# A change to a kernel

A Trainium2 kernel in Tile for eight cores. Each change is traced through the code before it is run; then its result is given, and at the end why.

## The inputs

From the reference program:

~~~python
D_MODEL = 1024
BATCH = 1
SEQ = 1024
DEPTH = 1
GRID_W = 64
D_CONV = 512
CONV_WIDTH = 31
N_HEADS = 8
HEAD_DIM = 64
D_ATTN = N_HEADS * HEAD_DIM
WIN_H_MAX = 8
WIN_W = 16
N_EXPERTS = 64
TOP_K = 8
N_GROUPS = 8
TOPK_GROUPS = 4
D_EXPERT = 256
D_SHARED = 256
ROUTE_SCALE = 2.5
DISPATCH_BLOCK = 128
EPS = 1e-6
SPLITS = (D_CONV, 2 * D_CONV, 2 * D_CONV + D_ATTN, 2 * D_CONV + 2 * D_ATTN,
          2 * D_CONV + 3 * D_ATTN, 2 * D_CONV + 3 * D_ATTN + D_MODEL)
D_IN = 2 * D_CONV + 3 * D_ATTN + 2 * D_MODEL
kernel_name = 'hybrid_conformer_natten_moe_block'
_drawn_inputs = setup_float32
def setup_float32(seed: int = 0) -> dict:
    key = jax.random.key(0)
    ks = jax.random.split(key, 24)
    L = DEPTH
    f32 = jnp.float32
    def nrm(k, shape, scale):
        return jax.random.normal(k, shape, f32) * scale
    return {
        'x': nrm(ks[0], (BATCH, SEQ, D_MODEL), 1.0),
        'norm_mix_g': 1.0 + nrm(ks[1], (L, D_MODEL), 0.02),
        'w_in': nrm(ks[2], (L, D_MODEL, D_IN), D_MODEL ** -0.5),
        'q_norm_g': 1.0 + nrm(ks[3], (L, HEAD_DIM), 0.02),
        'k_norm_g': 1.0 + nrm(ks[4], (L, HEAD_DIM), 0.02),
        'rpb': nrm(ks[5], (L, N_HEADS, 2 * WIN_H_MAX - 1, 2 * WIN_W - 1), 0.5),
        'conv_dw_w': nrm(ks[6], (L, CONV_WIDTH, 1, D_CONV), CONV_WIDTH ** -0.5),
        'conv_dw_b': nrm(ks[7], (L, D_CONV), 0.02),
        'conv_ln_g': 1.0 + nrm(ks[8], (L, D_CONV), 0.02),
        'conv_ln_b': nrm(ks[9], (L, D_CONV), 0.02),
        'w_conv_out': nrm(ks[10], (L, D_CONV, D_MODEL), D_CONV ** -0.5),
        'w_attn_out': nrm(ks[11], (L, D_ATTN, D_MODEL), D_ATTN ** -0.5),
        'w_o': nrm(ks[12], (L, D_MODEL, D_MODEL), D_MODEL ** -0.5),
        'norm_ffn_g': 1.0 + nrm(ks[13], (L, D_MODEL), 0.02),
        'w_router': nrm(ks[14], (L, D_MODEL, N_EXPERTS), D_MODEL ** -0.5),
        'router_bias': nrm(ks[15], (L, N_EXPERTS), 0.01),
        'w_exp_gate': nrm(ks[16], (L, N_EXPERTS, D_MODEL, D_EXPERT), D_MODEL ** -0.5),
        'w_exp_up': nrm(ks[17], (L, N_EXPERTS, D_MODEL, D_EXPERT), D_MODEL ** -0.5),
        'w_exp_down': nrm(ks[18], (L, N_EXPERTS, D_EXPERT, D_MODEL), D_EXPERT ** -0.5),
        'w_sh_gate': nrm(ks[19], (L, D_MODEL, D_SHARED), D_MODEL ** -0.5),
        'w_sh_up': nrm(ks[20], (L, D_MODEL, D_SHARED), D_MODEL ** -0.5),
        'w_sh_down': nrm(ks[21], (L, D_SHARED, D_MODEL), D_SHARED ** -0.5),
    }
def setup_float32(seed=0):
    import zlib
    import numpy as np
    out = dict(_drawn_inputs(seed))
    spreads = {}
    factors = {'q_norm_g': 2.783, 'k_norm_g': 2.877}
    for name, (base, spread) in spreads.items():
        noise = np.random.default_rng([zlib.crc32(name.encode()), seed]).standard_normal(out[name].shape)
        drawn = base * np.exp(spread * noise) if base else spread * noise
        out[name] = __import__('jax').numpy.asarray(drawn.astype(out[name].dtype))
    for name, factor in factors.items():
        out[name] = (out[name] * factor).astype(out[name].dtype)
    return out
def setup_inputs():
    return {k: jnp.asarray(v).astype(jnp.bfloat16) for k, v in setup_float32(0).items()}
~~~

## The kernel

This version passes the check below. Parts that the changes do not touch are left out, as marked.

~~~python
import numpy as np
import ml_dtypes
from concourse import bass, mybir
from concourse.replica_groups import get_cc_xor_peer_info
BF = mybir.dt.bfloat16
F16 = mybir.dt.float16
F32 = mybir.dt.float32
ALU = mybir.AluOpType
ACTF = mybir.ActivationFunctionType
AX = mybir.AxisListType
EPS = 1e-6
BIG = 1e30
C8 = ("core_a", "core_b", "hbm")
GROUP = [list(range(8))]
CAP = 32
FULL = CAP
LAST = 5
def input_shard_spec():
    return {
        "x": (None, C8, None),
        "rpb": (None, C8, None, None),
        "conv_dw_w": (None, None, None, C8),
        "conv_dw_b": (None, C8),
    }
def kernel(tc, ins, outs):
# ... lines 26 to 28 left out
    mm = nc.tensor.matmul
    V, A, G = nc.vector, nc.scalar, nc.gpsimd
    def after(inst, earlier):
        tc.add_manual_dep(inst.ins, earlier.ins.name,
                          mybir.DependencyInfo(mybir.DependencyClass.Sync, mybir.DependencyReason.DATA), reason="order")
    flow = []
    DEPTH = 3
    def bulk(out, in_):
        i = ld(out=out, in_=in_)
        if len(flow) >= DEPTH:
            after(i, flow[-DEPTH])
        flow.append(i)
        return i
    def bulk_rows(dst, src, step=128):
        k = src.shape[0] // 128
        q = step // 128
        v = src.rearrange("(k p) f -> p k f", p=128)
        for i in range(0, k, q):
            bulk(dst[:, i:i + q], v[:, i:i + q])
    def hold(trigger):
        flow.extend([trigger] * DEPTH)
    def exchange(dst, src, stream, **pat):
        with tc.collective(replica_groups=GROUP, shared_outs=[dst], sems=1, stream=stream) as cc:
            inc = cc.remote_dma_broadcast_einops(dst, src, remote_sem=cc.sems[0], **pat)
            cc.wait_inc(cc.sems[0], inc, acquire=[dst])
            return cc.last_trigger
# ... lines 55 to 71 left out
    with tc.sbuf_pool(name="persist", bufs=1) as pp:
        psa_pool = tc.psum_pool(name="psa", bufs=1)
        ps = psa_pool.__enter__()
        def b1(shape, dt, name):
            return ps.tile(shape, dt, name=name, tag="b1", bufs=4)
        def b2(shape, dt, name):
            return ps.tile(shape, dt, name=name, tag="b2", bufs=2)
        xo = pp.tile([128, 1024], BF, name="xo")
        ld(out=xo[:], in_=ins["x"][0])
        gmb = pp.tile([128, 1024], BF, name="gmb")
        ld(out=gmb[:], in_=ins["norm_mix_g"][0:1, :].to_broadcast([128, 1024]))
        lda = nc.scalar.dma_start
        def const(arr, dt, name):
            t = pp.tile(list(arr.shape), dt, name=name)
            src = nc.inline_tensor(arr, name=name + "_c")
            lda(out=t[:], in_=src[:, :])
            return t
        c16 = const(np.concatenate([np.eye(128), np.tile(np.eye(64), (2, 1)), np.triu(np.ones((128, 128)), 1),
                                    np.tile(np.arange(1, CAP + 1), (128, 1))], 1).astype(f16np), F16, "c16")
        id16, i2, tri, iot = c16[:, 0:128], c16[:, 128:192], c16[:, 192:320], c16[:, 320:320 + CAP]
        pid = nc.sync.partition_id()
        ones = pp.tile([128, 128], F16, name="ones")
        G.memset(ones[:], 1.0)
        expo = pp.tile([128, 8], F32, name="expo")
        V.memset(expo[:], -0.5)
        wca = pp.tile([128, 8, 1024], BF, name="wca")
        wcv, wat = wca[:, 0:4], wca[:, 4:8]
        wo = pp.tile([128, 8, 1024], BF, name="wo")
        wsg = pp.tile([128, 8, 512], BF, name="wsg")
        wsd = pp.tile([128, 2, 1024], BF, name="wsd")
        wrt = pp.tile([128, 8, 64], BF, name="wrt")
        NPRE = 5
        weg = [pp.tile([128, 8, 512], BF, name=f"weg{e}") for e in range(NPRE)]
        wed = [pp.tile([128, 2, 1024], BF, name=f"wed{e}") for e in range(NPRE)]
        lnr = pp.tile([128, 2, 512], F16, name="lnr")
        gfb = pp.tile([128, 1024], BF, name="gfb")
        rbb = pp.tile([128, 64], BF, name="rbb")
        ctr = pp.tile([128, 8, 64], F16, name="ctr")
        atr = pp.tile([128, 8, 64], F16, name="atr")
        gr = pp.tile([128, 8, 256], F16, name="gr")
        z = pp.tile([128, 512], F16, name="z")
        zt = pp.tile([128, 512], F16, name="zt")
        zs = pp.tile([128, 512], F16, name="zs")
        cat = pp.tile([128, 8, 128], F16, name="cat")
        lnst = pp.tile([128, 16], F32, name="lnst")
        with tc.manual_schedule(engines={mybir.EngineType.PE, mybir.EngineType.DVE, mybir.EngineType.Activation}):
            with tc.sbuf_pool(name="p1", bufs=1) as p1:
                wi = p1.tile([128, 8, 576], BF, name="wi")
                win = ins["w_in"][0].rearrange("(k p) f -> p k f", p=128)
                def wcols(parts):
                    return [ld(out=wi[:, :, off:off + width], in_=win[:, :, bass.ds(pid * width + base, width)])
                            for off, base, width in parts]
# ... lines 124 to 131 left out
                braw = p1.tile([128, 14, 64], BF, name="braw")
                junk = p1.tile([128, 512], F16, name="junk")
                junkv = p1.tile([128, 512], BF, name="junkv")
                ss = p1.tile([128, 2], F32, name="ss")
                A.activation(junk[:], xo[:, 0:512], ACTF.Square, accum_out=ss[:, 0:1])
                dww = p1.tile([31, 2, 64], BF, name="dww")
# ... lines 138 to 141 left out
                rpd = nc.dram_tensor("rpd", [15, 160], BF)
# ... lines 143 to 146 left out
                V.tensor_tensor_reduce(out=junkv[:], in0=xo[:, 512:1024], in1=xo[:, 512:1024], scale=1.0, scalar=0.0,
                                       op0=ALU.mult, op1=ALU.add, accum_out=ss[:, 1:2])
                rs = p1.tile([128, 1], F32, name="rs")
                V.tensor_tensor(out=rs[:], in0=ss[:, 0:1], in1=ss[:, 1:2], op=ALU.add)
# ... lines 151 to 153 left out
                for i in range(2):
                    hx = p1.tile([128, 512], F16, name=f"hx{i}")
# ... lines 156 to 158 left out
                    for k in range(4):
                        nc.tensor.transpose(hps[:, k, :], hx[:, k * 128:(k + 1) * 128], id16)
                    hto = p1.tile([128, 512], F16, name=f"hto{i}")
                    A.copy(hto[:], hps[:].rearrange("p k t -> p (k t)"))
                    htos.append(hto)
                    hts.append(p1.tile([128, 8, 4, 128], F16, name=f"ht{i}"))
                hd = [t[:].rearrange("p r k t -> p r (k t)") for t in hts]
                with tc.collective(replica_groups=GROUP, shared_outs=hd, sems=2, stream="A") as cc:
# ... lines 167 to 173 left out
                def hcol(k, lo, hi):
                    return hts[k // 4][:, lo:hi, k % 4, :]
                flow.append(trig)
                flow.extend([trig] * (DEPTH - 1))
# ... lines 178 to 180 left out
                qg = p1.tile([64, 2], BF, name="qg")
                ld(out=qg[:, 0:1], in_=ins["q_norm_g"][0].unsqueeze(1))
                ld(out=qg[:, 1:2], in_=ins["k_norm_g"][0].unsqueeze(1))
                dwb0 = p1.tile([128, 1], BF, name="dwb0")
                for i in range(2):
                    ld(out=dwb0[i * 64:(i + 1) * 64, :], in_=ins["conv_dw_b"][0].unsqueeze(1))
                qgf = p1.tile([64, 1], F32, name="qgf")
                dwb = p1.tile([128, 1], F32, name="dwb")
                def warm(n, ptile):
                    for _ in range(n):
                        mm(ptile[:, 0:512], lhsT=id16, rhs=xo[:, 0:512], start=True, stop=True)
                warm(7, b2([128, 512], F32, "warm"))
                wps = b1([128, 31], F32, "wps")
                mm(wps[:], lhsT=dww[:].rearrange("p a b -> p (a b)"), rhs=idb[0:31, 0:31], start=True, stop=True)
                wtab = p1.tile([128, 17, 2], F16, name="wtab")
                V.memset(wtab[:], 0.0)
                for lo, p, j0, k0, n in ((0, 0, 1, 1, 15), (0, 1, 1, 0, 16), (64, 0, 0, 0, 16), (64, 1, 1, 1, 15)):
                    V.tensor_scalar(wtab[lo:lo + 64, j0:j0 + n, p], wps[lo:lo + 64, bass.ds(k0, n, step=2)], 0.5, None, op0=ALU.mult)
                diag = p1.tile([128, 17, 2, 64], F16, name="diag")
# ... lines 200 to 208 left out
                lnb = p1.tile([128, 2, 512], BF, name="lnb")
# ... lines 210 to 218 left out
                def expert_loads(g, d, first):
                    loads = []
                    for dst, name in ((g[:, :, 0:256], "w_exp_gate"), (g[:, :, 256:512], "w_exp_up")):
                        src = ins[name][0].rearrange("e (k p) f -> p e k f", p=128)
                        for k in (0, 4):
                            loads.append((dst[:, k:k + 4], src[:, bass.ds(first, 1), k:k + 4].rearrange("p e k f -> p (e k) f")))
                    src = ins["w_exp_down"][0].rearrange("e (k p) f -> p e k f", p=128)
                    for k in range(2):
                        loads.append((d[:, k:k + 1], src[:, bass.ds(first, 1), k:k + 1].rearrange("p e k f -> p (e k) f")))
                    return loads
                def load_expert(e):
                    for dst, src in expert_loads(weg[e], wed[e], pid * 8 + e):
                        bulk(dst, src)
                load_expert(0)
                qkf = p1.tile([128, 8, 128], F32, name="qkf")
                qn = p1.tile([128, 8, 128], F16, name="qn")
                vt = p1.tile([128, 8, 64], F16, name="vt")
                qT = p1.tile([64, 1024], F16, name="qT")
                kT = p1.tile([64, 1024], F16, name="kT")
                qss = p1.tile([128, 16], F32, name="qss")
                qrs = p1.tile([128, 16], F32, name="qrs")
                aps = [b2([128, 512], F32, f"aps{h}") for h in range(2)]
                qps = [b1([128, 2, 192], F32, f"qps{pr}") for pr in range(4)]
                for kh in range(2):
                    for h in range(2):
                        for k in range(kh * 4, kh * 4 + 4):
                            mm(aps[h][:], lhsT=wi[:, k, 192:320], rhs=hcol(k, h * 4, h * 4 + 4), start=k == 0, stop=k == 7)
                    for pr in range(4):
                        for i in range(2):
                            for k in range(kh * 4, kh * 4 + 4):
                                t = pr * 2 + i
                                mm(qps[pr][:, i, :], lhsT=hcol(k, t, t + 1), rhs=wi[:, k, 0:192],
                                   start=(k == 0 and i == 0), stop=(k == 7 and i == 1), skip_group_check=True)
                u = p1.tile([128, 528], F16, name="u")
                V.memset(u[:, 0:8], 0.0)
                V.memset(u[:, 520:528], 0.0)
                for h in range(2):
                    th = p1.tile([64, 512], F16, name="th", bufs=2)
# ... lines 257 to 261 left out
                jq = p1.tile([128, 64], F32, name="jq")
                for pr in range(4):
                    sl = slice(pr * 2, pr * 2 + 2)
                    A.copy(qkf[:, sl, :], qps[pr][:, :, 0:128])
                    A.copy(vt[:, sl, :], qps[pr][:, :, 128:192])
                    for i in range(4):
                        v64 = qkf[:, pr * 2 + i // 2, (i % 2) * 64:(i % 2) * 64 + 64]
                        V.tensor_tensor_reduce(out=jq[:], in0=v64, in1=v64, scale=1.0, scalar=0.0, op0=ALU.mult, op1=ALU.add,
                                               accum_out=qss[:, pr * 4 + i:pr * 4 + i + 1])
                    s4 = slice(pr * 4, pr * 4 + 4)
                    V.tensor_scalar(qss[:, s4], qss[:, s4], 1.0 / 64, EPS, op0=ALU.mult, op1=ALU.add)
                    G.tensor_tensor(out=qrs[:, s4], in0=qss[:, s4], in1=expo[:, 0:4], op=ALU.pow)
                def norm_qk(pr):
                    sl = slice(pr * 2, pr * 2 + 2)
                    V.tensor_tensor(out=qn[:, sl, :].rearrange("p a (b d) -> p (a b) d", d=64),
                                    in0=qkf[:, sl, :].rearrange("p a (b d) -> p (a b) d", d=64),
                                    in1=qrs[:, pr * 4:pr * 4 + 4].unsqueeze(2).to_broadcast([128, 4, 64]), op=ALU.mult)
                def transpose_qk(pr):
                    tps = b1([128, 2, 128], F16, "tps")
                    for i in range(2):
                        nc.tensor.transpose(tps[:, i, :], qn[:, pr * 2 + i, :], id16)
                    cl = slice(pr * 256, pr * 256 + 256)
                    A.activation(qT[:, cl], tps[0:64].rearrange("p a b -> p (a b)"), ACTF.Copy, scale=qgf[:])
                    V.tensor_copy(kT[:, cl], tps[64:128].rearrange("p a b -> p (a b)"))
                V.scalar_tensor_tensor(out=qgf[:], in0=qg[:, 0:1], scalar=-0.125, in1=qg[:, 1:2], op0=ALU.mult, op1=ALU.mult)
                V.tensor_copy(dwb[:], dwb0[:])
                bt = p1.tile([128, 14, 64], BF, name="bt")
                for hf in range(2):
                    fps = b1([128, 7, 64], F32, "fps")
                    mm(fps[:], lhsT=flt, rhs=braw[:, hf * 7:hf * 7 + 7, :], start=True, stop=True)
                    V.tensor_tensor(out=bt[:, hf * 7:hf * 7 + 7, :], in0=fps[:],
                                    in1=mask.unsqueeze(1).to_broadcast([128, 7, 64]), op=ALU.add)
                bi = p1.tile([128, 9, 64], BF, name="bi")
# ... lines 295 to 300 left out
                def conv(lo, hi):
                    for j in range(lo, hi):
                        mm(cps[:], lhsT=diag[:, j].rearrange("p q c -> p (q c)"), rhs=u[:, j:j + 512], start=j == 0, stop=j == 16)
                conv(0, 17)
                norm_qk(2)
# ... lines 306 to 308 left out
                oa = p1.tile([128, 8, 64], F16, name="oa")
                blk = {}
                def rows(b):
                    if b < 2:
                        return 0, 8, bt[:, 6 - 2 * b:14 - 2 * b, :]
                    if b < 6:
                        return 2 * b - 4, 9, bi[:]
                    return 8, 8, bt[:, 14 - 2 * b:22 - 2 * b, :]
                def att_scores(b):
                    r0, nr, bias = rows(b)
                    n = nr * 64
                    sps = b2([128, 1024], F32, "sps")
                    mm(sps[:, 0:512], lhsT=qT[:, b * 128:(b + 1) * 128], rhs=kT[:, r0 * 64:r0 * 64 + 512], start=True, stop=True)
                    if nr == 9:
                        mm(sps[:, 512:576], lhsT=qT[:, b * 128:(b + 1) * 128], rhs=kT[:, r0 * 64 + 512:r0 * 64 + 576], start=True, stop=True)
                    sm = p1.tile([128, 576], F32, name="sm", bufs=2)
                    mn = p1.tile([128, 1], F32, name="mn", bufs=2)
                    V.tensor_tensor_reduce(out=sm[:, 0:n], in0=sps[:, 0:n], in1=bias.rearrange("p a b -> p (a b)"), scale=1.0, scalar=3e38,
                                           op0=ALU.add, op1=ALU.min, accum_out=mn[:])
                    pe = p1.tile([128, 576], F16, name="pe", bufs=3)
                    sume = p1.tile([128, 1], F32, name="sume", bufs=3)
                    A.activation(pe[:, 0:n], sm[:, 0:n], ACTF.Exp, scale=-1.0, bias=mn[:], accum_out=sume[:])
                    blk[b] = (pe, sume)
                def att_transpose(b):
# ... lines 333 to 335 left out
                    for i in range(4):
                        nc.tensor.transpose(pps[:, i, :], pe[:, i * 128:(i + 1) * 128], id16)
                    if nr == 9:
                        nc.tensor.transpose(pps[0:64, 4, :], pe[:, 512:576], id16)
                    pT = p1.tile([128, 5, 128], F16, name="pT", bufs=2)
                    V.tensor_copy(pT[:, 0:4, :], pps[:, 0:4, :])
                    if nr == 9:
                        V.tensor_copy(pT[0:64, 4, :], pps[0:64, 4, :])
                    rec = p1.tile([128, 1], F32, name="rec", bufs=2)
                    V.reciprocal(rec[:], sume[:])
                    blk[b] = (pT, rec)
                def att_out(b):
                    r0, nr, _ = rows(b)
                    pT, rec = blk[b]
                    ops = b1([128, 64], F32, "ops")
                    for i in range(4):
                        mm(ops[:], lhsT=pT[:, i, :], rhs=vt[:, r0 // 2 + i, :], start=i == 0, stop=(i == 3 and nr == 8))
                    if nr == 9:
                        mm(ops[:], lhsT=pT[0:64, 4, :], rhs=vt[0:64, r0 // 2 + 4, :], start=False, stop=True)
                    A.activation(oa[:, b, :], ops[:], ACTF.Copy, scale=rec[:])
                gt = p1.tile([128, 8, 2, 128], F16, name="gt")
                gates = [(m, h, k) for m in range(2) for h in range(2) for k in range(8)]
                gtile = {}
                def gate_steps(n):
                    for m, h, k in gates[:n]:
                        if k == 0:
                            gtile[0] = b1([128, 512], F32, "gps")
                        gps = gtile[0]
                        mm(gps[:], lhsT=wi[:, k, 320 + m * 128:448 + m * 128], rhs=hcol(k, h * 4, h * 4 + 4),
                           start=k == 0, stop=k == 7)
                        if k == 7:
                            A.activation(gt[:, h * 4:(h + 1) * 4, m, :], gps[:].rearrange("p (a b) -> p a b", a=4), ACTF.Tanh, scale=0.5)
                    del gates[:n]
                cv = p1.tile([64, 1024], F16, name="cv")
# ... lines 370 to 376 left out
                for j in range(8):
                    nc.tensor.transpose(ctp[:, j, :], cv[:, j * 128:(j + 1) * 128], id16[0:64, 0:64])
                ct = p1.tile([128, 8, 64], F16, name="ct")
                V.tensor_copy(ct[:], ctp[:])
                exchange(ctr[:], ct[:], "A", rearrange="R p S f -> S p R f")
                att_scores(1)
                gate_steps(4)
                c2 = ctr[:].rearrange("p r f -> p (r f)")
                for b in range(8):
# ... lines 386 to 403 left out
                    if b == 5:
                        exchange(gr[:], gt[:].rearrange("p s m t -> p s (m t)"), "C", rearrange="R p S f -> S p R f")
                        p4 = b1([128, 4, 128], F16, "p4")
                        for k in range(4):
                            nc.tensor.transpose(p4[:, k, :], zs[:, k * 128:(k + 1) * 128], id16)
                        V.tensor_copy(cat[:, 0:4, :], p4[:])
                hold(exchange(atr[:], oa[:], "B", rearrange="R p S f -> S p R f"))
                for e in range(1, 3):
                    load_expert(e)
            with tc.sbuf_pool(name="p2", bufs=1, reuse_waits="tile") as p2:
                weg.append(p2.tile([128, 8, 512], BF, name="weg5"))
                wed.append(p2.tile([128, 2, 1024], BF, name="wed5"))
                for t in (wca, wo):
                    weg.append(t[:, 0:4].rearrange("p a (b f) -> p (a b) f", b=2))
                    wed.append(t[:, 4:6])
                ycs = []
                for hf in range(2):
                    yc = b1([128, 4, 128], F32, "yc")
                    for j in range(4):
                        c0 = (hf * 4 + j) * 128
                        for k in range(4):
                            mm(yc[:, j, :], lhsT=wcv[:, k, c0:c0 + 128], rhs=cat[:, k, :], start=k == 0, stop=k == 3)
                    ycs.append(yc)
                t1s = []
                for hf in range(2):
                    t1 = p2.tile([128, 4, 128], F16, name=f"t1{hf}")
# ... lines 430 to 433 left out
                for k in range(4):
                    nc.tensor.transpose(p5[:, k, :], a2[:, k * 128:(k + 1) * 128], id16)
                A.copy(cat[:, 4:8, :], p5[:])
                mT = p2.tile([128, 8, 128], F16, name="mT")
                for hf in range(2):
                    ya = b1([128, 4, 128], F32, "ya")
                    for j in range(4):
                        c0 = (hf * 4 + j) * 128
                        for k in range(4):
                            mm(ya[:, j, :], lhsT=wat[:, k, c0:c0 + 128], rhs=cat[:, 4 + k, :], start=k == 0, stop=k == 3)
                    t2 = p2.tile([128, 4, 128], F16, name="t2", bufs=2)
                    V.scalar_tensor_tensor(out=t2[:], in0=gr[:, hf * 4:hf * 4 + 4, 128:256], scalar=1.0, in1=ya[:], op0=ALU.add, op1=ALU.mult)
                    V.tensor_tensor(out=mT[:, hf * 4:hf * 4 + 4, :], in0=t1s[hf][:], in1=t2[:], op=ALU.add)
                i64f = p2.tile([128, 64], F32, name="i64f")
                G.iota(i64f[:], pattern=[[1, 64]], base=0, channel_multiplier=0, allow_small_or_imprecise_dtypes=True)
                rbh = p2.tile([128, 64], F32, name="rbh")
                V.tensor_scalar(rbh[:], rbb[:], 0.5, None, op0=ALU.add)
                x2 = p2.tile([128, 1024], F32, name="x2")
                x2g = p2.tile([128, 1024], F16, name="x2g")
                h2T = p2.tile([128, 8, 128], F16, name="h2T")
                xps = [b2([128, 512], F32, f"xps{n}") for n in range(2)]
                ss2 = p2.tile([128, 2], F32, name="ss2")
                junk2 = p2.tile([128, 512], F16, name="junk2")
                for n in range(2):
                    for j in range(8):
                        mm(xps[n][:], lhsT=mT[:, j, :], rhs=wo[:, j, n * 512:(n + 1) * 512], start=j == 0, stop=j == 7)
                for n in range(2):
                    hs = slice(n * 512, (n + 1) * 512)
                    V.scalar_tensor_tensor(out=x2[:, hs], in0=xps[n][:], scalar=0.5, in1=xo[:, hs], op0=ALU.mult, op1=ALU.add)
                    A.activation(junk2[:], x2[:, hs], ACTF.Square, scale=1.0 / 32, accum_out=ss2[:, n:n + 1])
                    V.tensor_tensor(out=x2g[:, hs], in0=x2[:, hs], in1=gfb[:, hs], op=ALU.mult)
                    h2p = b1([128, 4, 128], F16, "h2p")
                    for k in range(4):
                        nc.tensor.transpose(h2p[:, k, :], x2g[:, n * 512 + k * 128:n * 512 + (k + 1) * 128], id16)
                    A.activation(h2T[:, n * 4:n * 4 + 4], h2p[:], ACTF.Copy, scale=0.5)
                s1 = p2.tile([128, 1], F32, name="s1")
                V.tensor_scalar(s1[:], ss2[:, 0:1], ss2[:, 1:2], EPS, op0=ALU.add, op1=ALU.add)
                r2 = p2.tile([128, 1], F32, name="r2")
                G.tensor_tensor(out=r2[:], in0=s1[:], in1=expo[:, 0:1], op=ALU.pow)
                lps = b1([128, 64], F32, "lps")
                for k in range(8):
                    mm(lps[:], lhsT=h2T[:, k, :], rhs=wrt[:, k, :], start=k == 0, stop=k == 7)
                sc = p2.tile([128, 64], F32, name="sc")
                A.activation(sc[:], lps[:], ACTF.Tanh, scale=r2[:])
                wtile = b1([128, 512], F32, "warm2")
                warm(11, wtile)
                h2 = p2.tile([128, 1024], F16, name="h2")
                bs = p2.tile([128, 64], F32, name="bs")
                V.scalar_tensor_tensor(out=bs[:], in0=sc[:], scalar=0.5, in1=rbh[:], op0=ALU.mult, op1=ALU.add)
                m8 = p2.tile([128, 8, 8], F32, name="m8")
                for g in range(8):
                    V.max(out=m8[:, g, :], in_=bs[:, g * 8:(g + 1) * 8])
                gs = p2.tile([128, 8], F32, name="gs")
                V.tensor_tensor(out=gs[:], in0=m8[:, :, 0], in1=m8[:, :, 1], op=ALU.add)
                g8 = p2.tile([128, 8], F32, name="g8")
                V.max(out=g8[:], in_=gs[:])
                V.tensor_scalar(gs[:], gs[:], g8[:, 3:4], -BIG, op0=ALU.is_lt, op1=ALU.mult)
                V.tensor_tensor(out=bs[:].rearrange("p (g e) -> p g e", g=8), in0=bs[:].rearrange("p (g e) -> p g e", g=8),
                                in1=gs[:].unsqueeze(2).to_broadcast([128, 8, 8]), op=ALU.add)
                V.max(out=g8[:], in_=bs[:])
                sel = p2.tile([128, 64], F16, name="sel")
                V.tensor_scalar(sel[:], bs[:], g8[:, 7:8], None, op0=ALU.is_ge)
                V.tensor_scalar(h2[:], x2g[:], r2[:], None, op0=ALU.mult)
                pos = b1([128, 2, 64], F32, "pos")
                mm(pos[:, 0], lhsT=tri, rhs=sel[:], start=True, stop=True)
                mm(pos[:, 1], lhsT=ones[:], rhs=sel[:], start=True, stop=True)
                pm1 = p2.tile([128, 64], F16, name="pm1")
                V.scalar_tensor_tensor(out=pm1[:], in0=pos[:, 0], scalar=1.0, in1=sel[:], op0=ALU.add, op1=ALU.mult)
                cov = p2.tile([128, 64], F32, name="cov")
                over = p2.tile([128, 1], F32, name="over")
                overi = p2.tile([128, 1], mybir.dt.int32, name="overi")
                V.scalar_tensor_tensor(out=cov[:], in0=pos[:, 1], scalar=float(FULL), in1=ones[:, 0:64], op0=ALU.is_gt, op1=ALU.mult, accum_out=over[:])
                V.tensor_copy(overi[:, 0:1], over[:])
                psa_pool.__exit__(None, None, None)
                psb_pool = tc.psum_pool(name="psb", bufs=1, reuse_waits="tile")
                ps2 = psb_pool.__enter__()
                def bm(shape, dt, name):
                    return ps2.tile(shape, dt, name=name, tag="m", bufs=6)
                acc = [ps2.tile([128, 512], F32, name=f"acc{n}") for n in range(2)]
                pm3 = pm1[:].rearrange("p (s e) -> p s e", s=8)
                state, ohs = {}, {}
                def onehot(e):
                    oh = p2.tile([128, 8, CAP], F16, name="oh", bufs=3)
                    V.tensor_tensor(out=oh[:], in0=iot.unsqueeze(1).to_broadcast([128, 8, CAP]),
                                    in1=pm3[:, :, e:e + 1].to_broadcast([128, 8, CAP]), op=ALU.is_equal)
                    ohs[e] = oh
                def dispatch(e):
                    oh = ohs[e]
                    xs = p2.tile([128, 8, 8, CAP], F16, name="xs", bufs=2)
                    for k2 in range(4):
                        xp = bm([128, 2, 256], F32, "xp")
                        for i in range(2):
                            k = k2 * 2 + i
                            mm(xp[:, i, :], lhsT=h2[:, k * 128:(k + 1) * 128], rhs=oh[:].rearrange("p s a -> p (s a)"), start=True, stop=True)
                        dst = xs[:, :, k2 * 2:k2 * 2 + 2, :].rearrange("p s k a -> p k s a")
                        src = xp[:].rearrange("p k (s a) -> p k s a", s=8)
                        if k2 % 2 == 0:
                            A.copy(dst, src)
                        else:
                            V.tensor_copy(dst, src)
                    xr = p2.tile([128, 8, 8, CAP], F16, name="xr", bufs=2)
                    t = exchange(xr[:].rearrange("p r k a -> p r (k a)"), xs[:].rearrange("p s k a -> p s (k a)"), "A",
                                 rearrange="R p S f -> S p R f")
                    state[e] = [xr]
                    return t
                def weigh(e):
                    woh = p2.tile([128, 8, CAP], F16, name="woh", bufs=2)
                    V.tensor_tensor(out=woh[:], in0=ohs[e][:], in1=wt3[:, :, e:e + 1].to_broadcast([128, 8, CAP]), op=ALU.mult)
                    ohs[e] = woh
                def weigh_t(e):
                    wps2 = bm([128, 2, 128], F16, "wps2")
                    for b in range(2):
                        nc.tensor.transpose(wps2[:, b, :], ohs[e][:].rearrange("p s (a b) -> p b (s a)", b=2)[:, b, :], id16)
                    woT = p2.tile([128, 2, 128], F16, name="woT", bufs=4)
                    A.copy(woT[:], wps2[:])
                    state[e].append(woT)
                def expert_up(e):
                    xr = state[e][0]
                    gp = bm([128, 2, 256], F32, "gp")
                    up = bm([128, 2, 256], F32, "up")
                    for f in range(2):
                        for k in range(8):
                            mm(gp[:, f, :], lhsT=weg[e][:, k, f * 128:(f + 1) * 128], rhs=xr[:, :, k, :], start=k == 0, stop=k == 7)
                    for f in range(2):
                        for k in range(8):
                            mm(up[:, f, :], lhsT=weg[e][:, k, 256 + f * 128:384 + f * 128], rhs=xr[:, :, k, :], start=k == 0, stop=k == 7)
                    th = p2.tile([128, 2, 256], F16, name="eth", bufs=2)
                    A.activation(th[:], gp[:], ACTF.Tanh, scale=0.5)
                    sg = p2.tile([128, 2, 256], F32, name="esg", bufs=2)
                    V.scalar_tensor_tensor(out=sg[:], in0=th[:], scalar=1.0, in1=gp[:], op0=ALU.add, op1=ALU.mult)
                    ac = p2.tile([128, 2, 8, CAP], F16, name="eac", bufs=3)
                    V.tensor_tensor(out=ac[:].rearrange("p f s a -> p f (s a)"), in0=sg[:], in1=up[:], op=ALU.mult)
                    state[e].append(ac)
                def expert_down(e):
                    ac = state[e][1]
                    av = ac[:].rearrange("p f s (a b) -> p f b (s a)", b=2)
                    y = p2.tile([128, 2, 1024], F16, name="y", bufs=2)
                    yr = p2.tile([128, 2, 1024], F16, name="yr", bufs=2)
                    for b in range(2):
                        for n in range(2):
                            yp = bm([128, 512], F32, "yp")
                            for f in range(2):
                                mm(yp[:], lhsT=av[:, f, b, :], rhs=wed[e][:, f, n * 512:(n + 1) * 512], start=f == 0, stop=f == 1)
                            if n == 0:
                                A.copy(y[:, b, 0:512], yp[:])
                            else:
                                V.tensor_copy(y[:, b, 512:1024], yp[:])
                    exchange(yr[:], y[:], "B", rearrange="R (S a) b f -> S (R a) b f")
                    state[e].append(yr)
                def combine(e):
                    woT, yr = state[e][2], state[e][3]
                    for n in range(2):
                        for b in range(2):
                            mm(acc[n][:], lhsT=woT[:, b, :], rhs=yr[:, b, n * 512:(n + 1) * 512], start=False, stop=False,
                               skip_group_check=True)
                onehot(0)
                onehot(1)
                dispatch(0)
                wsum = p2.tile([128, 1], F32, name="wsum")
                wt = p2.tile([128, 64], F32, name="wt")
                V.tensor_scalar(sc[:], sc[:], 0.5, 0.5, op0=ALU.mult, op1=ALU.add)
                V.scalar_tensor_tensor(out=wt[:], in0=sel[:], scalar=1.0, in1=sc[:], op0=ALU.mult, op1=ALU.mult, accum_out=wsum[:])
                V.reciprocal(wsum[:], wsum[:])
                wt16 = p2.tile([128, 64], F16, name="wt16")
                V.tensor_scalar(wt16[:], wt[:], wsum[:], 1.25, op0=ALU.mult, op1=ALU.mult)
                hr2 = p2.tile([128, 1], F32, name="hr2")
                V.scalar_tensor_tensor(out=hr2[:], in0=r2[:], scalar=2.0, in1=r2[:], op0=ALU.mult, op1=ALU.mult)
                wt3 = wt16[:].rearrange("p (s e) -> p s e", s=8)
                trig = dispatch(1)
                sgu = bm([128, 512], F32, "sgu")
                for k in range(8):
                    mm(sgu[:], lhsT=h2T[:, k, :], rhs=wsg[:, k, :], start=k == 0, stop=k == 7)
                onehot(2)
                sth = p2.tile([128, 256], F16, name="sth")
                sg = p2.tile([128, 256], F32, name="sg")
                sact = p2.tile([128, 256], F16, name="sact")
                sT = p2.tile([128, 2, 128], F16, name="sT")
                flag = nc.values_load(overi[0:1, 0:1], min_val=0, max_val=64)
                with tc.If(flag > 0):
                    wov = p2.tile([128, 64], F32, name="wov")
                    V.scalar_tensor_tensor(out=wov[:], in0=pm1[:], scalar=float(FULL), in1=wt16[:], op0=ALU.is_gt, op1=ALU.mult)
                    jo = p2.tile([128, 64], F32, name="jo")
                    mx = p2.tile([128, 8], F32, name="mx")
                    ix = p2.tile([128, 8], mybir.dt.uint32, name="ix")
                    ixf = p2.tile([128, 1], F32, name="ixf")
                    wcol = p2.tile([128, 1], F32, name="wcol")
                    with tc.For_i(0, flag, 1):
                        V.max(out=mx[:], in_=cov[:])
                        V.max_index(out=ix[:], in_max=mx[:], in_values=cov[:])
                        V.tensor_copy(ixf[:], ix[:, 0:1])
                        V.tensor_scalar(jo[:], i64f[:], ixf[:], None, op0=ALU.is_equal)
                        which = nc.sync.value_load(ix[0:1, 0:1], min_val=0, max_val=63)
                        og, od_ = weg[3], wed[3]
                        for dst, src in expert_loads(og, od_, which):
                            ld(out=dst, in_=src)
                        V.scalar_tensor_tensor(out=cov[:], in0=jo[:], scalar=0.5, in1=cov[:], op0=ALU.is_lt, op1=ALU.mult)
                        V.scalar_tensor_tensor(out=jo[:], in0=jo[:], scalar=1.0, in1=wov[:], op0=ALU.mult, op1=ALU.mult, accum_out=wcol[:])
                        ogu = bm([128, 512], F32, "ogu")
                        for k in range(8):
                            mm(ogu[:], lhsT=h2T[:, k, :], rhs=og[:, k, :], start=k == 0, stop=k == 7)
                        A.activation(sth[:], ogu[:, 0:256], ACTF.Tanh, scale=r2[:])
                        V.scalar_tensor_tensor(out=sg[:], in0=sth[:], scalar=1.0, in1=ogu[:, 0:256], op0=ALU.add, op1=ALU.mult)
                        V.scalar_tensor_tensor(out=sact[:], in0=sg[:], scalar=hr2[:], in1=ogu[:, 256:512], op0=ALU.mult, op1=ALU.mult)
                        otp = bm([128, 2, 128], F16, "otp")
                        for f in range(2):
                            nc.tensor.transpose(otp[:, f, :], sact[:, f * 128:(f + 1) * 128], id16)
                        V.tensor_copy(sT[:], otp[:])
                        for n in range(2):
                            oy = bm([128, 512], F32, "oy")
                            for f in range(2):
                                mm(oy[:], lhsT=sT[:, f, :], rhs=od_[:, f, n * 512:(n + 1) * 512], start=f == 0, stop=f == 1)
                            hs = slice(n * 512, (n + 1) * 512)
                            V.scalar_tensor_tensor(out=x2[:, hs], in0=oy[:], scalar=wcol[:], in1=x2[:, hs], op0=ALU.mult, op1=ALU.add)
                hold(trig)
                for e in range(3, 8):
# ... lines 649 to 653 left out
                for e in range(LAST):
                    expert_up(e)
                    if e == 0:
                        stp = bm([128, 2, 128], F16, "stp")
                        for f in range(2):
                            nc.tensor.transpose(stp[:, f, :], sact[:, f * 128:(f + 1) * 128], id16)
                        V.tensor_copy(sT[:], stp[:])
                        for f in range(2):
                            for n in range(2):
                                mm(acc[n][:], lhsT=sT[:, f, :], rhs=wsd[:, f, n * 512:(n + 1) * 512], start=f == 0, stop=False,
                                   skip_group_check=True)
                    dispatch(e + 2)
# ... lines 666 to 673 left out
                for e in fin:
# ... lines 675 to 680 left out
                    if e == LAST:
                        combine(LAST - 1)
                ne = len(fin)
                ylast, yrlast, outp = [], [], []
                for q in range(4):
                    o = (q % 2) * ne * 512
                    ylast.append(weg[1 + q // 2][:].rearrange("p a f -> p (a f)")[:, o:o + ne * 512].rearrange("p (g f) -> p g f", f=256))
                    yrlast.append(weg[3 + q // 2][:].rearrange("p a f -> p (a f)")[:, o:o + ne * 512].rearrange("p (g f) -> p g f", f=256))
                    outp.append(wed[2][:, 0, q * 256:(q + 1) * 256])
                def down_piece(q):
                    for i, e in enumerate(fin):
                        av = state[e][1][:].rearrange("p f s (a b) -> p f b (s a)", b=2)
                        yp = bm([128, 2, 256], F32, "yl")
                        for b in range(2):
                            for f in range(2):
                                mm(yp[:, b, :], lhsT=av[:, f, b, :], rhs=wed[e][:, f, q * 256:(q + 1) * 256], start=f == 0, stop=f == 1)
                        if (q * ne + i) % 2 == 0:
                            A.copy(ylast[q][:, i * 2:i * 2 + 2], yp[:])
                        else:
                            V.tensor_copy(ylast[q][:, i * 2:i * 2 + 2], yp[:])
                    exchange(yrlast[q], ylast[q], "AB"[q % 2], rearrange="R (S a) g f -> S (R a) g f")
                def combine_piece(q):
                    n, lo = q // 2, (q % 2) * 256
                    for i, e in enumerate(fin):
                        for b in range(2):
                            mm(acc[n][:, lo:lo + 256], lhsT=state[e][2][:, b, :], rhs=yrlast[q][:, i * 2 + b, :], start=False,
                               stop=e == 7 and b == 1, skip_group_check=True)
                    V.tensor_tensor(out=outp[q], in0=acc[n][:, lo:lo + 256], in1=x2[:, q * 256:(q + 1) * 256], op=ALU.add)
                for q in range(4):
                    down_piece(q)
                    if q == 3:
                        combine_piece(0)
                wps3 = bm([128, 512], F32, "wps3")
                for q in range(1, 4):
                    warm(1, wps3)
                    combine_piece(q)
                dsts = [weg[0][:].rearrange("p a f -> p (a f)")[:, h * 2048:(h + 1) * 2048].rearrange("p (r f) -> p r f", r=8)
                        for h in range(2)]
                dsts += [wed[h][:].rearrange("p a f -> p (a f)").rearrange("p (r f) -> p r f", r=8) for h in range(2)]
# ... lines 720 to 726 left out
~~~

## The check

Each version is built for the chip and then run in the instruction-level simulator with its race detector on. The run must end, and the outputs must be finite and agree with the reference within bounds. A version can fail by a data race, a semaphore race, a deadlock, NaN or inf, wrong values, a read of memory that it has not written, or a refusal by the build. The simulator fills memory that was never written with NaN and refuses most reads of bytes that still belong to an earlier tile. Tile gives a tile its slot at its first write; tiles of one tag take their slots in the order in which the code first writes them, while other ready work may be reordered; a deadlock over slots is found when the kernel is built.

## Change 1, to the kernel above

~~~diff
--- before.py
+++ after.py
@@ -477,7 +477,7 @@
                 A.activation(sc[:], lps[:], ACTF.Tanh, scale=r2[:])
                 wtile = b1([128, 512], F32, "warm2")
                 warm(11, wtile)
-                h2 = p2.tile([128, 1024], F16, name="h2")
+                h2 = p2.tile([128, 1024], BF, name="h2")
                 bs = p2.tile([128, 64], F32, name="bs")
                 V.scalar_tensor_tensor(out=bs[:], in0=sc[:], scalar=0.5, in1=rbh[:], op0=ALU.mult, op1=ALU.add)
                 m8 = p2.tile([128, 8, 8], F32, name="m8")
@@ -503,23 +503,31 @@
                 over = p2.tile([128, 1], F32, name="over")
                 overi = p2.tile([128, 1], mybir.dt.int32, name="overi")
                 V.scalar_tensor_tensor(out=cov[:], in0=pos[:, 1], scalar=float(FULL), in1=ones[:, 0:64], op0=ALU.is_gt, op1=ALU.mult, accum_out=over[:])
+                cnt = p2.tile([128, 64], F32, name="cnt")
+                A.copy(cnt[:], pos[:, 1])
+                cntr = p2.tile([128, 8, 8], F32, name="cntr")
+                exchange(cntr[:], cnt[:].rearrange("p (s e) -> p s e", s=8), "C", rearrange="R p S f -> S p R f")
                 V.tensor_copy(overi[:, 0:1], over[:])
+                most = p2.tile([128, 8], mybir.dt.int32, name="most")
                 psa_pool.__exit__(None, None, None)
                 psb_pool = tc.psum_pool(name="psb", bufs=1, reuse_waits="tile")
                 ps2 = psb_pool.__enter__()
                 def bm(shape, dt, name):
-                    return ps2.tile(shape, dt, name=name, tag="m", bufs=6)
+                    return ps2.tile(shape, dt, name=name, tag="m", bufs=4)
                 acc = [ps2.tile([128, 512], F32, name=f"acc{n}") for n in range(2)]
+                gp, up = (ps2.tile([128, 2, 256], F32, name=n) for n in ("gp", "up"))
+                for t in (gp, up):
+                    V.memset(t[:], 0.0)
                 pm3 = pm1[:].rearrange("p (s e) -> p s e", s=8)
                 state, ohs = {}, {}
                 def onehot(e):
-                    oh = p2.tile([128, 8, CAP], F16, name="oh", bufs=3)
+                    oh = p2.tile([128, 8, CAP], BF, name="oh", bufs=3)
                     V.tensor_tensor(out=oh[:], in0=iot.unsqueeze(1).to_broadcast([128, 8, CAP]),
                                     in1=pm3[:, :, e:e + 1].to_broadcast([128, 8, CAP]), op=ALU.is_equal)
                     ohs[e] = oh
                 def dispatch(e):
                     oh = ohs[e]
-                    xs = p2.tile([128, 8, 8, CAP], F16, name="xs", bufs=2)
+                    xs = p2.tile([128, 8, 8, CAP], BF, name="xs", bufs=2)
                     for k2 in range(4):
                         xp = bm([128, 2, 256], F32, "xp")
                         for i in range(2):
@@ -531,7 +539,7 @@
                             A.copy(dst, src)
                         else:
                             V.tensor_copy(dst, src)
-                    xr = p2.tile([128, 8, 8, CAP], F16, name="xr", bufs=2)
+                    xr = p2.tile([128, 8, 8, CAP], BF, name="xr", bufs=2)
                     t = exchange(xr[:].rearrange("p r k a -> p r (k a)"), xs[:].rearrange("p s k a -> p s (k a)"), "A",
                                  rearrange="R p S f -> S p R f")
                     state[e] = [xr]
@@ -549,14 +557,15 @@
                     state[e].append(woT)
                 def expert_up(e):
                     xr = state[e][0]
-                    gp = bm([128, 2, 256], F32, "gp")
-                    up = bm([128, 2, 256], F32, "up")
-                    for f in range(2):
-                        for k in range(8):
-                            mm(gp[:, f, :], lhsT=weg[e][:, k, f * 128:(f + 1) * 128], rhs=xr[:, :, k, :], start=k == 0, stop=k == 7)
-                    for f in range(2):
-                        for k in range(8):
-                            mm(up[:, f, :], lhsT=weg[e][:, k, 256 + f * 128:384 + f * 128], rhs=xr[:, :, k, :], start=k == 0, stop=k == 7)
+                    ne = nc.tensor.value_load(most[0:1, e:e + 1], min_val=1, max_val=CAP)
+                    rin, rout = (nc.tensor.shape_register(4 + (e % 2) * 2 + i) for i in range(2))
+                    nc.tensor.move_shape([rin, rout], [[(1, ne), (8 * CAP, 8)], [(1, ne), (CAP, 8)]])
+                    for t, c in ((gp, 0), (up, 256)):
+                        for f in range(2):
+                            o = t[:, f, :].rearrange("p (s a) -> p s a", a=CAP).shape_from_register(rout)
+                            for k in range(8):
+                                mm(o, lhsT=weg[e][:, k, c + f * 128:c + (f + 1) * 128], rhs=xr[:, :, k, :].shape_from_register(rin),
+                                   start=k == 0, stop=k == 7)
                     th = p2.tile([128, 2, 256], F16, name="eth", bufs=2)
                     A.activation(th[:], gp[:], ACTF.Tanh, scale=0.5)
                     sg = p2.tile([128, 2, 256], F32, name="esg", bufs=2)
@@ -589,6 +598,9 @@
                 onehot(0)
                 onehot(1)
                 dispatch(0)
+                mostf = p2.tile([128, 8], F32, name="mostf")
+                V.tensor_reduce(mostf[:], cntr[:].rearrange("p r e -> p e r"), axis=AX.X, op=ALU.max)
+                V.tensor_scalar(most[:], mostf[:], 1.0, float(CAP), op0=ALU.max, op1=ALU.min)
                 wsum = p2.tile([128, 1], F32, name="wsum")
                 wt = p2.tile([128, 64], F32, name="wt")
                 V.tensor_scalar(sc[:], sc[:], 0.5, 0.5, op0=ALU.mult, op1=ALU.add)
@@ -627,7 +639,7 @@
                         for dst, src in expert_loads(og, od_, which):
                             ld(out=dst, in_=src)
                         V.scalar_tensor_tensor(out=cov[:], in0=jo[:], scalar=0.5, in1=cov[:], op0=ALU.is_lt, op1=ALU.mult)
-                        V.scalar_tensor_tensor(out=jo[:], in0=jo[:], scalar=1.0, in1=wov[:], op0=ALU.mult, op1=ALU.mult, accum_out=wcol[:])
+                        V.scalar_tensor_tensor(out=jo[:], in0=jo[:], scalar=2.0, in1=wov[:], op0=ALU.mult, op1=ALU.mult, accum_out=wcol[:])
                         ogu = bm([128, 512], F32, "ogu")
                         for k in range(8):
                             mm(ogu[:], lhsT=h2T[:, k, :], rhs=og[:, k, :], start=k == 0, stop=k == 7)
~~~

### Trace

1. The hunks, in order.
- `h2` goes from F16 to BF, same 2048 bytes per partition.
- `cnt`, `cntr`, `most` are new p2 tiles (256, 256, 32 bytes). `A.copy` reads `pos[:, 1]`, and a new exchange runs on stream "C".
- Tag "m" falls from 6 to 4 buffers. `gp` and `up` become permanent PSUM tiles, zeroed by VectorE.
- `oh`, `xs`, `xr` become BF.
- `expert_up` loads `ne`, writes shape registers 4 to 7, and runs its 32 matmuls with register shapes.
- `mostf` and `most` are computed after `dispatch(0)`.
- The overflow loop's `scalar=1.0` becomes `2.0`.

2. BF operands. `h2` is written by `V.tensor_scalar(h2[:], x2g[:], r2[:], ...)` and read only as `lhsT` in `dispatch`. `oh` holds 0 or 1, exact in BF, so the dispatch matmul picks single rows, and `xs` stores the already rounded value exactly. Only one rounding to 8 bits of mantissa is added, before the experts; the weights are BF already. `weigh` multiplies `ohs[e][:]` (BF) by `wt3` (F16) into `woh`, still F16, so `weigh_t` still transposes F16 with `id16` into F16. The router uses `h2T`, which stays F16, so selection does not move.

3. Count exchange. `mm(pos[:, 1], lhsT=ones[:], rhs=sel[:], ...)` puts the 64 column totals on every partition. `cnt` viewed as (s e) sends block S to core S; core S stores source R at `cntr[:, R, :]`. Thus `cntr[p, r, e]` is the number of core r's tokens for local expert e. All 8x8 entries are delivered, 32 bytes per source and partition. The wait is `cc.wait_inc(..., acquire=[dst])`, and the reader, `V.tensor_reduce`, reads `cntr`, so it follows that acquire. Ahead of this exchange, stream "C" carries only `gr`, waited for in the same helper.

4. Can that exchange deadlock? Each core issues "C" after `cov`, then "A" for dispatch(0), in the same order everywhere. The send's data needs only `pos`, which depends on nothing later. VectorE blocks at `mostf`, after its dispatch(0) copies. Every peer's send therefore precedes the block, and no cycle forms.

5. `most`. Reduce over r gives the maximum; clamp `max 1.0`, `min 32.0`; counts are exact small floats, so int32 conversion is exact. `value_load(..., min_val=1, max_val=CAP)` agrees. `most` is declared before PSUM pools change, but written after `dispatch(0)` and first read in `expert_up(0)`, much later in code. The write precedes the read under the same name.

6. PSUM space. The old pool was 4 single banks plus 2 double banks: 8. The new one is 4 + 2 (`acc`) + 1 + 1 = 8. The new `A.copy` of `pos` and VectorE's reads of `pos` share a bank and are serialised by tile tracking; the copy stands before `psa_pool.__exit__`, and the new pool waits by tile.

7. Are 4 "m" slots enough? `xp`, `wps2`, `yp`, `yl` each die at one copy. `sgu` is the long one: written before the `If`, and its reader is not printed (the shared `sact` must be produced in lines 649 to 653 or so), so one slot may be held across the loop. The body then uses `ogu`, `otp`, `oy`, `oy`. With three free slots, `ogu` is last read by the `sact` instruction, before `otp` is copied and well before the second `oy`. Slots come from a free pool, so the second `oy` can take `ogu`'s. A strict rotation would instead reach `sgu`, but the allocator is a free pool, so that suspicion finds no support. `expert_up` no longer takes any "m" slot.

8. Shape arithmetic. For `xr[:, :, k, :]` of [8, 8, 32], the inner step is 1 and the r step is 256 = `8 * CAP`; `rin` says `(1, ne), (8 * CAP, 8)`. The output viewed (s a) has steps 1 and 32; `rout` says `(1, ne), (CAP, 8)`. With ne = 20, column s\*32+a for a < 20 is written in both, in matching order. With ne = 32 it is the old full 256 columns, half a bank per f.

9. Shape register reuse. e = 0 uses 4, 5; e = 1 uses 6, 7; e = 2 uses 4, 5 again. Could the rewrite overtake e = 0's matmuls? Expert 1's first matmul writes `gp`, which ACT and VectorE read after expert 0's group; `up` likewise. So expert 0's `gp` matmuls are complete before expert 1 writes `gp`, its `up` matmuls before expert 1 writes `up`, and the rewrite for e = 2 comes behind expert 1's instructions in the code. The eighth expert, e = 7, uses 6, 7 after e = 5, same argument.

10. Accumulation bits. f = 0 finishes with k = 7 before f = 1 starts with k = 0 in the same bank. The Trainium skill's PSUM page states that a first matmul clears the bits of the whole bank but not the data, so f = 0's finished sums survive. Nothing else accumulates in those banks.

11. Unwritten columns. `A.activation(th[:], gp[:], ...)` reads all 512 columns, though only a < ne are written. First trip: `V.memset(t[:], 0.0)` supplies zeros, fp32, legal for VectorE to PSUM. Middle trip: if e = 2 had ne = 29 and e = 3 has 18, columns 18 to 28 hold expert 2's finite sums. They become finite rows of `y`. In `combine`, `woT` comes from `oh` times weight; a slot past the sender's count has no matching `pm1`, so its weight is 0 and 0 times finite is 0. The last trip, e = 7, is alike. Every real slot satisfies a < min(count, 32) <= ne, since ne is the maximum over senders. No token is cut.

12. Single `gp` and `up`. Expert e+1's matmuls wait for expert e's `th`, `sg` and `ac`, which are issued straight after its matmuls and before `dispatch(e + 2)`. That costs overlap but closes no cycle. The names `ne`, `t`, `o` in `expert_up` are local; the later `ne = len(fin)` is separate.

13. Overflow scale. `h2T` carries 0.5, so `ogu` is half the unnormalised gate: `sg` = silu(g)/r2. `sact` = `sg` \* 2 r2^2 \* up/(2 r2) = silu(g)·up. The main path has `sg` = 2 silu(g), matching `wt16` with 1.25 to give 2.5. Overflow with 1.25 gives only half the route scale, so `2.0` is the right factor; it can only bring results closer to the reference.

14. SBUF. Printed persist tiles: about 128160 bytes. Printed p2 tiles before the change: 12288 spare expert, 18848 through `g8`, 576 for `sel`, `pm1`, `cov`, `over`, `overi`, then 46592 for the rotating expert tiles, 448 weights, 2560 shared, 640 overflow: 81952. Sum 210112; the change adds 256 + 256 + 32 + 32 = 576, giving 210688 against about 208 KiB. It fits by about 2,100 on printed lines; hidden tiles could eat that, but none is shown.

15. Weighing. No certain fault emerges. The remaining risks are a builder limit on register-shaped matmuls, the thin SBUF margin, and four slots with `sgu` held. The riskiest new access is the full read of partly written `gp` and `up`; `V.memset(t[:], 0.0)` and the zero weights close it. A pass is expected.

Verdict before the run: it passes the check (chance of passing: 72 in 100).

### Result

The version deadlocked.

~~~text
concourse.bass_interp.DeadlockException: Deadlock detected!
Tile ogu_1091 (needed by I-1050, BassTileConditionalBlock from kernel.py::624) is waiting for a slot of tag 'm' of pool 'psb' (bufs=4); only 1 of that tag's slots is held (by sgu_1021), but this control-flow block can't start until as many are free as its body uses.
Tile xr_1231 (needed by I-1232, InstRemoteDMABroadcastHostgenTriggerAnt from kernel.py::51) is waiting for a slot of tag 'xr' (without tag= or offset=, a tile's tag is its name) of pool 'p2' (bufs=2); all of that tag's slots are held by xr_1016, xr_982.
If the tiles on a line above must be live at the same time, raise bufs= for their tag or give some of them another tag.
Core 0, ins I-1115, InstDMACopy from kernel.py::37 deadlocked waiting for instruction I-1083, InstDMACopy from kernel.py::640 to complete in instruction I-1115
Core 0, ins I-1115, InstDMACopy from kernel.py::37 deadlocked waiting for instruction I-1094, InstMatmult from kernel.py::645 to complete in instruction I-1115
Core 0, ins I-1115, InstDMACopy from kernel.py::37 deadlocked waiting for instruction I-1093, InstMatmult from kernel.py::645 to complete in instruction I-1115
Core 0, ins I-1115, InstDMACopy from kernel.py::37 deadlocked waiting for instruction I-1088, InstDMACopy from kernel.py::640 to start in instruction I-1115
Core 0, ins I-1116, InstDMACopy from kernel.py::37 deadlocked waiting for instruction I-1098, InstMatmult from /o
~~~

## Trying a fix

The first message line says the block at line 624 waits for tag 'm' (bufs=4) with only sgu_1021 holding a slot. `sgu` is filled before `tc.If(flag > 0)`; its reader likely stands in left-out lines after it. The body's `ogu`, `otp` and two `oy` ask for four slots, and the block starts only when all are free: 4 + 1 = 5. The change's `bufs=4` set this off; step 7 counted reuse inside the body instead. xr_1231 waits because xr_982 and xr_1016 serve experts behind the block. The last line is cut. All eight banks are taken, so `bufs` cannot rise. With `sgu` held on 'm', the body must ask for at most three. `gp` and `up` are idle between their memsets and `expert_up(0)`, so `ogu` and `oy` fit there, leaving `otp` alone on 'm'.

~~~diff
--- before.py
+++ after.py
@@ -641,7 +641,7 @@
                         V.scalar_tensor_tensor(out=cov[:], in0=jo[:], scalar=0.5, in1=cov[:], op0=ALU.is_lt, op1=ALU.mult)
                         V.scalar_tensor_tensor(out=jo[:], in0=jo[:], scalar=2.0, in1=wov[:], op0=ALU.mult, op1=ALU.mult, accum_out=wcol[:])
-                        ogu = bm([128, 512], F32, "ogu")
+                        ogu = gp[:].rearrange("p f a -> p (f a)")
                         for k in range(8):
-                            mm(ogu[:], lhsT=h2T[:, k, :], rhs=og[:, k, :], start=k == 0, stop=k == 7)
+                            mm(ogu[:, 0:512], lhsT=h2T[:, k, :], rhs=og[:, k, :], start=k == 0, stop=k == 7)
                         A.activation(sth[:], ogu[:, 0:256], ACTF.Tanh, scale=r2[:])
                         V.scalar_tensor_tensor(out=sg[:], in0=sth[:], scalar=1.0, in1=ogu[:, 0:256], op0=ALU.add, op1=ALU.mult)
@@ -652,9 +652,9 @@
                         V.tensor_copy(sT[:], otp[:])
                         for n in range(2):
-                            oy = bm([128, 512], F32, "oy")
+                            oy = (gp, up)[n][:].rearrange("p f a -> p (f a)")
                             for f in range(2):
-                                mm(oy[:], lhsT=sT[:, f, :], rhs=od_[:, f, n * 512:(n + 1) * 512], start=f == 0, stop=f == 1)
+                                mm(oy[:, 0:512], lhsT=sT[:, f, :], rhs=od_[:, f, n * 512:(n + 1) * 512], start=f == 0, stop=f == 1)
                             hs = slice(n * 512, (n + 1) * 512)
-                            V.scalar_tensor_tensor(out=x2[:, hs], in0=oy[:], scalar=wcol[:], in1=x2[:, hs], op0=ALU.mult, op1=ALU.add)
+                            V.scalar_tensor_tensor(out=x2[:, hs], in0=oy[:, 0:512], scalar=wcol[:], in1=x2[:, hs], op0=ALU.mult, op1=ALU.add)
                 hold(trig)
                 for e in range(3, 8):
~~~

The block now needs one 'm' slot, and `sgu` leaves three, so it can start and the experts behind it can release `xr`. No bank is added. The body leaves finite sums in `gp` and `up`, which zero weights cancel as they do an earlier expert's leftovers, and `ogu` is read before `oy` overwrites it. What may still show is a fault the deadlock hid, above all in the register-shaped matmuls of `expert_up`. Chance of passing: 77 in 100.

The patched version passed the check.

The run confirms that the block can start once its body asks for one "m" slot; the patched version was not run on a chip. The patch cures the fault and keeps the whole change. By the slot count, moving `ogu` alone would leave three, so moving `oy` is spare room. `ogu` and the first `oy` now share `gp`'s bank. No run tested the `2.0` alone. The place of `sgu`'s reader was a guess at left-out lines.

## Why change 1 failed

As the message puts it, this control-flow block can't start until as many of the slots of tag 'm' are free as its body uses. Where another tile of the tag is held across the block, as `sgu` is here, it and the tiles of the body must therefore fit in `bufs` together. Before the change `bufs=6` covered the five slots with one to spare.

On a chip. The build stops while the instructions are being ordered, so no program exists and nothing reaches a chip.

The trace in hindsight. Step 7 failed. Its reading that `ogu` is last read by the `sact` instruction is true, but its conclusion that "the second `oy` can take `ogu`'s", so that three free slots are enough, is false: a conditional block is scheduled as one discrete unit, and its slots must be free before it starts. Step 7 had already listed all the tiles; adding 4 + 1 against `bufs=4` would have shown the shortage, given `sgu` held across the block, which step 7 allowed for and the message confirms. Step 15 still named "four slots with `sgu` held" as a risk, yet forecast a pass.

Step 13's factor holds: `sact` is silu(g)·up against a weight scaled by 1.25, so `2.0` gives the full route scale; the patched version keeps that line. Step 11's argument about finite leftovers under zero weights also covers what the patched loop body leaves in `gp` and `up`.

To carry over. When a change lowers `bufs` of a tag used inside a `tc.If` or loop, or adds tiles of that tag to the body or live across it, and another tile of the tag is held across the block, as `sgu` is here, add every slot the body asks for to the slots of such tiles, and compare the sum with `bufs`; in this run, possible reuse inside the body did not lower it.
